# A change to a kernel

A Trainium2 kernel in Tile for eight cores. Each change is traced through the code before it is run; then its result is given, and at the end why.

## The inputs

From the reference program:

~~~python
D_MODEL = 1024
BATCH = 1
SEQ = 256
DEPTH = 2
HEAD_DIM = 64
N_ATTN_HEADS = D_MODEL // HEAD_DIM
N_DIFF_HEADS = N_ATTN_HEADS // 4
DIL_GROUPS = ((128, 1), (512, 4), (2048, 16))
HEADS_PER_DIL = (N_ATTN_HEADS - N_DIFF_HEADS) // len(DIL_GROUPS)
N_DIL_HEADS = HEADS_PER_DIL * len(DIL_GROUPS)
DIL_WIDTH = N_DIL_HEADS * HEAD_DIM
DIFF_QK_DIM = HEAD_DIM // 2
DIFF_QK_WIDTH = N_DIFF_HEADS * 2 * DIFF_QK_DIM
DIFF_V_WIDTH = N_DIFF_HEADS * HEAD_DIM
ATTN_IN_WIDTH = 3 * DIL_WIDTH + 2 * DIFF_QK_WIDTH + DIFF_V_WIDTH
ATTN_SPLITS = [DIL_WIDTH, 2 * DIL_WIDTH, 3 * DIL_WIDTH,
               3 * DIL_WIDTH + DIFF_QK_WIDTH, 3 * DIL_WIDTH + 2 * DIFF_QK_WIDTH]
BLOCK = 128
HGRN_HEADS = 8
HGRN_EXPAND = 128
HGRN_FORGET_DIM = HGRN_HEADS * HGRN_EXPAND
HGRN_VDIM = D_MODEL // HGRN_HEADS
HGRN_CHUNK = 64
HGRN_IN_WIDTH = 2 * HGRN_FORGET_DIM + 2 * D_MODEL
D_FF = 2816
N_EXPERTS = 8
TOP_K = 2
D_FF_EXPERT = 3584
N_EVEN = (DEPTH + 1) // 2
N_ODD = DEPTH // 2
def setup_float32(seed: int = 0) -> dict:
    key = jax.random.key(0)
    ks = iter(jax.random.split(key, 40))
    nrm = lambda shape, scale: jax.random.normal(next(ks), shape, F32) * scale
    gain = lambda shape: 1.0 + nrm(shape, 0.02)
    D, E, O = D_MODEL, N_EVEN, N_ODD
    return {
        "x": nrm((BATCH, SEQ, D), 1.0),
        "attn_norm": gain((E, D)),
        "attn_w_in": nrm((E, D, ATTN_IN_WIDTH), D ** -0.5),
        "dil_q_gain": gain((E, HEAD_DIM)),
        "dil_k_gain": gain((E, HEAD_DIM)),
        "diff_q_gain": gain((E, DIFF_QK_DIM)),
        "diff_k_gain": gain((E, DIFF_QK_DIM)),
        "diff_lambda_q1": nrm((E, DIFF_QK_DIM), 0.1),
        "diff_lambda_k1": nrm((E, DIFF_QK_DIM), 0.1),
        "diff_lambda_q2": nrm((E, DIFF_QK_DIM), 0.1),
        "diff_lambda_k2": nrm((E, DIFF_QK_DIM), 0.1),
        "diff_out_gain": gain((E, HEAD_DIM)),
        "attn_w_out": nrm((E, D, D), D ** -0.5),
        "ffn_norm": gain((E, D)),
        "ffn_w_gate": nrm((E, D, D_FF), D ** -0.5),
        "ffn_w_up": nrm((E, D, D_FF), D ** -0.5),
        "ffn_w_down": nrm((E, D_FF, D), D_FF ** -0.5),
        "hgrn_norm": gain((O, D)),
        "hgrn_w_in": nrm((O, D, HGRN_IN_WIDTH), D ** -0.5),
        "hgrn_lb_logits": nrm((DEPTH, HGRN_FORGET_DIM), 0.5),
        "hgrn_out_gain": gain((O, HGRN_VDIM)),
        "hgrn_w_out": nrm((O, D, D), D ** -0.5),
        "moe_norm": gain((O, D)),
        "moe_w_router": nrm((O, D, N_EXPERTS), D ** -0.5),
        "moe_w_gate": nrm((O, N_EXPERTS, D, D_FF_EXPERT), D ** -0.5),
        "moe_w_up": nrm((O, N_EXPERTS, D, D_FF_EXPERT), D ** -0.5),
        "moe_w_down": nrm((O, N_EXPERTS, D_FF_EXPERT, D), D_FF_EXPERT ** -0.5),
    }
def setup_float32(seed=0):
    import zlib
    import numpy as np
    out = dict(_drawn_inputs(seed))
    spreads = {}
    factors = {'dil_q_gain': 3.86,
     'dil_k_gain': 2.762,
     'diff_q_gain': 3.966,
     'diff_k_gain': 3.127,
     'diff_lambda_q1': 2.787,
     'diff_lambda_k1': 8.0,
     'diff_out_gain': 2.781,
     'hgrn_out_gain': 2.766,
     'ffn_norm': 3.067,
     'moe_norm': 3.418}
    for name, (base, spread) in spreads.items():
        noise = np.random.default_rng([zlib.crc32(name.encode()), seed]).standard_normal(out[name].shape)
        drawn = base * np.exp(spread * noise) if base else spread * noise
        out[name] = __import__('jax').numpy.asarray(drawn.astype(out[name].dtype))
    for name, factor in factors.items():
        out[name] = (out[name] * factor).astype(out[name].dtype)
    return out
def setup_inputs():
    return {k: jnp.asarray(v).astype(jnp.bfloat16) for k, v in setup_float32(0).items()}
~~~

## The kernel

This version passes the check below. Parts that the changes do not touch are left out, as marked.

~~~python
import contextlib
import math
import numpy as np
import ml_dtypes
import concourse.bass as bass
from concourse import mybir
from concourse.kernels.custom_comms.mesh import tile_mesh_allgather_device, tile_mesh_alltoall_device
F32 = mybir.dt.float32
F16 = mybir.dt.float16
BF = mybir.dt.bfloat16
I32 = mybir.dt.int32
U16 = mybir.dt.uint16
AF = mybir.ActivationFunctionType
ALU = mybir.AluOpType
AX = mybir.AxisListType
ALL = ("core_a", "core_b", "hbm")
RG = [list(range(8))]
EPS = 1e-6
LAM_INIT = 0.8 - 0.6 * math.exp(-0.3 * 0)
def input_shard_spec():
    return {
        "attn_w_out": (None, None, ALL),
# ... lines 23 to 35 left out
BIG = 1e30
def const_tables():
    slopes = 2.0 ** (-8.0 * (np.arange(16) + 1.0) / 16)
    par = np.zeros((8, 128, 16), np.float32)
    for r in range(8):
        h = r // 2
        for slot, hd in enumerate((h, 8 + h, 4 + h, 12 + h)):
            par[r, :, slot] = -slopes[hd]
        par[r, :, 4 + r] = 1.0
        par[r, :, 12] = 128.0 if r % 2 else 1e32
    c = np.arange(16)
    t = np.arange(256)
# ... lines 48 to 57 left out
    def __init__(self, base, size):
        self.o, self.end = base, base + size
    def __call__(self, nbytes):
        o = self.o
        self.o += (nbytes + 31) // 32 * 32
        assert self.o <= self.end, (self.o, self.end)
        return o
SZ = {F32: 4, F16: 2, BF: 2, I32: 4}
def kernel(tc, ins, outs):
# ... lines 67 to 73 left out
    TOTAL = P_SZ + X_SZ + E1_SZ + E2_SZ + GU_SZ
# ... lines 75 to 79 left out
    with tc.sbuf_pool(name="sb", bufs=1) as pool, nc.allow_low_precision("fp16 activations"), nc.allow_non_contiguous_dma("weights"), contextlib.ExitStack() as es, tc.manual_schedule(engines={mybir.EngineType.PE, mybir.EngineType.Activation, mybir.EngineType.DVE, mybir.EngineType.SP}):
        def T(b, name, shape, dt):
            n = SZ[dt]
            for s in shape[1:]:
                n *= s
            return pool.tile(shape, dt, name=name, offset=b(n))
# ... lines 86 to 155 left out
        def colload(t, c, ap, p0, n):
            g.dma_start(out=t[p0:p0 + n, c:c + 1], in_=ap.rearrange("o d -> d o"))
# ... lines 158 to 179 left out
        def wload(out_, in_, probe, units=4):
            todo.append((out_, in_, probe, units))
        def pump(upto=None, hold=None):
            while todo and (upto is None or issued[0] < upto):
                out_, in_, probe, units = todo.pop(0)
                nc.sync.dma_start(out=out_, in_=in_)
                probes.append((probe, units))
                issued[0] += 1
                while sum(u for _, u in probes) >= 16:
                    nc.sync.value_load(probes.pop(0)[0])
            if hold is not None:
                nc.sync.value_load(hold.bitcast(I32))
# ... lines 192 to 197 left out
        def kload(t, src, n):
            for h in range(4):
                wload(t[:, 2 * h:2 * h + 2, :], src.rearrange("(k p) f -> p k f", p=128)[:, 2 * h:2 * h + 2, :], t[0:1, 2 * h + 1, n - 2:n].bitcast(I32), 3 if n < 512 else 4)
        kload(wfg, ins["ffn_w_gate"][0], 352)
        kload(wfu, ins["ffn_w_up"][0], 352)
# ... lines 203 to 213 left out
        def load_gu(b):
            pair = []
            for j, src in enumerate((mg, mu)):
                t = pool.tile([128, 8, 512], BF, name=f"wgu{b}_{j}", offset=GU0 + (2 * b + j) * 8192)
                kload(t, src[:, b * 512:(b + 1) * 512], 512)
                pair.append(t)
            wgu.append(pair)
        wdn = []
        def load_dn(n):
            for i in range(len(wdn), len(wdn) + n):
                off = E20 + i * 2048 if i < 12 else E10 + (i - 12) * 2048 if i < 24 else GU0 + (i - 24) * 2048
                t = pool.tile([128, 4, 256], BF, name=f"wdn{i}", offset=off)
                f0, c0 = i % 7 * 512, i // 7 * 256
                wload(t[:], md[f0:f0 + 512, c0:c0 + 256].rearrange("(k p) d -> p k d", p=128), t[0:1, 3, 254:256].bitcast(I32))
                wdn.append(t)
        for b in range(4):
            load_gu(b)
# ... lines 231 to 240 left out
        wps = psW.tile([128, 256], F32, name="wps")
        def warm(n):
            for _ in range(n):
                nc.tensor.matmul(wps[:], lhsT=wz[:, 0:128], rhs=wz[:], start=True, stop=True)
        def table(func):
            s.activation(tdum[0:1, 1:2], tdum[0:1, 0:1], func)
# ... lines 247 to 250 left out
        with tc.psum_pool(name="psA", bufs=1, reuse_waits="tile") as ps:
# ... lines 252 to 266 left out
            for i in range(2):
                pt = ps.tile([128, 8, 128], BF, name=f"ptx{i}", tag=f"b{i}")
# ... lines 269 to 281 left out
            for i in range(2):
                s.activation(junk[:, 0:1024], xt[i][:], AF.Square, accum_out=ssx[:, bass.ds((ahalf if i == 0 else 1 - ahalf), 1)])
            bias = T(bA, "bias", [128, 4, 256], F32)
            ebt = T(bA, "ebt", [128, 2], F32)
            rsx = T(bA, "rsx", [128, 2], F32)
            s.activation(rsx[:], ssx[:], AF.Sqrt, scale=1.0 / 1024, bias=epsc[:])
            pq = ps.tile([128, 256], F32, name="pq", tag="b2")
            pk = [ps.tile([128, n], F32, name=f"pk{i}", tag=("b3", "b0", "b1")[i]) for i, n in enumerate((256, 128, 128))]
            pv = [ps.tile([128, 256], F32, name=f"pv{t}", tag=("b4", "b2")[t]) for t in range(2)]
            def proj(o, t, s0, s1, c0, first, last):
                for z, hx in enumerate((hi, lo)):
                    for k in range(8):
                        nc.tensor.matmul(o[:, c0:c0 + (s1 - s0) * 64], lhsT=hx[:, k, t * 128:(t + 1) * 128], rhs=wqkv[:, k, s0:s1, :], start=first and k + z == 0, stop=last and k + z == 8)
                        if s0 == 0 and z == 0:
                            warm(1)
            nst = [T(bA, f"nst{i}", [128, 5], F32) for i in range(3)]
            sqs = [T(bA, f"sqs{i}", [128, 256], F32) for i in range(2)]
            xn = [T(bA, f"xn{i}", [128, 256], F32) for i in range(3)]
            def norm(i, src, h0, h1, mid=lambda: None):
                c0, c1 = h0 * 64, (h1 * 64 if h1 < 5 else 256)
                sq = sqs[i % 2]
                n = nst[i]
# ... lines 304 to 327 left out
            def gains():
                v.tensor_copy(gqb[0:64, 1:2], gqb[0:64, 0:1])
                v.tensor_copy(gkb[0:64, 1:2], gkb[0:64, 0:1])
                v.tensor_scalar(gcol[:], gqb[:], 0.125, None, ALU.mult)
                v.tensor_copy(gk32[:], gkb[:])
                v.tensor_scalar(gcol[64:128, 1:2], gqb[64:128, 1:2], 32.0 ** -0.5, None, ALU.mult)
                v.tensor_tensor(gcol[:], gcol[:], gk32[:], ALU.mult)
            def mkbias(i):
                v.tensor_scalar(bias[:, i, :], dist[:], par[:, i:i + 1], None, ALU.mult)
# ... lines 337 to 339 left out
            pqT = ps.tile([128, 2, 128], F32, name="pqT", tag="b5")
# ... lines 341 to 352 left out
            def vproj(n):
                for t, z, k in vlist[:n]:
                    nc.tensor.matmul(pv[t][:], lhsT=(hi, lo)[z][:, k, t * 128:(t + 1) * 128], rhs=wqkv[:, k, 8:12, :], start=k + z == 0, stop=k + z == 8)
                del vlist[:n]
# ... lines 357 to 359 left out
            pkT = ps.tile([128, 2, 256], F32, name="pkT", tag="b6")
            def vscale(t):
                v.tensor_scalar(vs[:, t, :], pv[t][:], rsx[:, t:t + 1], None, ALU.mult)
# ... lines 363 to 369 left out
            sA = ps.tile([128, 512], F32, name="sA", tag="b0")
            sB = ps.tile([128, 256], F32, name="sB", tag="b3")
            sD = [ps.tile([128, 256], F32, name=f"sD{i}", tag=("b5", "b1")[i]) for i in range(2)]
# ... lines 373 to 395 left out
            Z = T(bA, "Z", [128, 3], F32)
# ... lines 397 to 416 left out
            pp4 = [ps.tile([128, 2, 128], F32, name=f"ppt{b}", tag=("b5", "b1", "b6", "b0")[b]) for b in range(4)]
            PT = T(Bump(hi_off, 4096), "PT", [128, 8, 128], F16)
            pm = [ps.tile([128, 128], F32, name=f"pm{f}", tag=("b3", "b4")[f]) for f in range(2)]
            pm2 = [None]
            pd = ps.tile([128, 128], F32, name="pd", tag="b2")
# ... lines 422 to 424 left out
            def pvm(b):
                f, g2 = b // 2, b % 2
                if b == 2:
                    pm2[0] = ps.tile([128, 128], F32, name="pm2", tag="b0")
                for t in range(2):
                    nc.tensor.matmul((pm2[0] if b == 2 else pm[f])[g2 * 64:(g2 + 1) * 64, :], lhsT=vs[:, t, b * 64:(b + 1) * 64], rhs=PT[:, 2 * b + t, :], start=t == 0, stop=t == 1)
            def ptm(b):
                for t in range(2):
                    o = (0, 512, 256)[b] + t * 128
                    nc.tensor.matmul(pp4[b][:, t, :], lhsT=Pm[:, o:o + 128], rhs=dg[:], start=True, stop=True)
# ... lines 435 to 458 left out
        def send_h(ph_, gc, h, hall, ss_in, upto):
# ... lines 460 to 462 left out
            pr = psS.tile([128, 2], F32, name="pssr", tag="prs")
# ... lines 464 to 472 left out
        def rstd_token(ss_in):
            v.tensor_reduce(rtok[:], ss_in[:].rearrange("p r t -> p t r"), AX.X, ALU.add)
            s.activation(rtok[:], rtok[:], AF.Sqrt, bias=epsc[:], scale=1.0 / 1024)
            v.reciprocal(rtok[:], rtok[:])
        def bcast_mm(ps_tile, col_, scr):
            v.tensor_copy(scr[:], col_[:].unsqueeze(2).to_broadcast([128, 2, 128]))
            for t in range(2):
                nc.tensor.matmul(ps_tile[:, t * 128:(t + 1) * 128], lhsT=scr[:, t, :], rhs=id32, start=True, stop=True)
# ... lines 481 to 493 left out
        if True:
            with tc.psum_pool(name="psO", bufs=1, reuse_waits="tile") as ps:
                po = ps.tile([128, 256], F32, name="po")
# ... lines 497 to 505 left out
            with tc.psum_pool(name="psF", bufs=1, reuse_waits="tile") as ps:
                FT = [(0, 128), (128, 128), (256, 96)]
# ... lines 508 to 514 left out
                prs = psS.tile([128, 256], F32, name="prs", tag="prs")
                pgt = []
                for i, (f0, fn) in enumerate(FT):
                    pg = [ps.tile([128, 256], F32, name=f"pg{i}{j}", tag=f"g{2 * (i % 2) + j}") for j in range(2)]
                    for j, w in enumerate((wfg, wfu)):
                        for k in range(8):
                            nc.tensor.matmul(pg[j][0:fn, :], lhsT=w[:, k, f0:f0 + fn], rhs=hallB[:, k, :], start=k == 0, stop=k == 7)
                        if i == 0 and j == 0:
                            bcast_mm(prs, rtok, rex)
                            s.activation(rstd[:], prs[:], AF.Copy)
                    t = gu[i % 2]
                    v.tensor_tensor(t[0][0:fn, :], pg[0][0:fn, :], rstd[0:fn, :], ALU.mult)
                    s.activation(sil[i % 2][0:fn, :], t[0][0:fn, :], AF.Silu)
                    v.tensor_tensor(t[1][0:fn, :], pg[1][0:fn, :], rstd[0:fn, :], ALU.mult)
                    v.tensor_tensor(hid[0:fn, i, :], sil[i % 2][0:fn, :], t[1][0:fn, :], ALU.mult)
                snd = T(bE2, "snd", [128, 8, 256], F16)
                pd2 = [ps.tile([128, 2, 256], F32, name=f"pd2{i}", tag=f"g{i}") for i in (2, 3, 0, 1)]
                def fdown(b, i0, i1):
                    for i in range(i0, i1):
                        for j in range(2):
                            f0, fn = FT[i]
                            d = 2 * b + j
                            nc.tensor.matmul(pd2[b][:, j, :], lhsT=wfd[0:fn, i, d * 128:(d + 1) * 128], rhs=hid[0:fn, i, :], start=i == 0 and j == 0, stop=i == 2 and j == 1)
                fdown(0, 0, 2)
                fdown(1, 0, 2)
# ... lines 540 to 551 left out
                pr2 = ps.tile([128, 256], F32, name="pr2", tag="g0")
# ... lines 553 to 557 left out
            with tc.psum_pool(name="psH", bufs=1, reuse_waits="tile") as ps:
# ... lines 559 to 568 left out
                pg2 = ps.tile([128, 128], F32, name="pg2", tag="t3")
# ... lines 570 to 576 left out
                prs = psS.tile([128, 256], F32, name="prs2", tag="prs")
                pp = {a: ps.tile([128, 256], F32, name=f"pp{a}", tag=f"pp{a}") for a in (1, 0, 3)}
# ... lines 579 to 581 left out
                def proj(a):
                    for k in range(8):
                        nc.tensor.matmul(pp[a][:], lhsT=whi[:, k, a, :], rhs=hallB[:, k, :], start=k == 0, stop=k == 7)
# ... lines 585 to 592 left out
                pvh = ps.tile([128, 2, 128], F32, name="pvh", tag="t1")
# ... lines 594 to 601 left out
                G = T(bH, "G", [128, 4, 2, 32], F32)
                R = T(bH, "R", [128, 4, 2, 32], F32)
# ... lines 604 to 618 left out
                def bc(t, b):
                    return t[:, :, b, 31:32].to_broadcast([128, 4, 32])
                KT = T(bH, "KT", [128, 4, 2, 32], F32)
                QT = T(bH, "QT", [128, 4, 2, 32], F32)
                QE = T(bH, "QE", [128, 4, 2, 32], F16)
                QV = T(bH, "QV", [128, 3, 64], F16)
                KS = T(bH, "KS", [128, 4, 2, 32], F16)
# ... lines 626 to 638 left out
                v.tensor_tensor(KT[:], k4, R[:], ALU.mult)
                v.tensor_tensor(KT[:, :, 0, :], KT[:, :, 0, :], bc(G, 0), ALU.mult)
                v.tensor_tensor(QT[:, :, 0, :], QT[:, :, 0, :], bc(R, 0), ALU.mult)
                v.tensor_tensor(KS[:].rearrange("p a b c -> p a (b c)"), KTf, G[:, :, 1, 31:32].to_broadcast([128, 4, 64]), ALU.mult)
                v.tensor_tensor(nrm[3][:], pp[3][:], rstd[:], ALU.mult)
                psc2 = ps.tile([128, 2, 64], F32, name="psc2", tag="t2")
                pks = ps.tile([128, 2, 128], F16, name="pks", tag="t3")
                for c in range(4):
                    nc.tensor.matmul(psc2[(c % 2) * 64:(c % 2) * 64 + 64, c // 2, :], lhsT=KTf[:, c, :], rhs=QTf[:, c, :], start=True, stop=True)
                for t in range(2):
                    nc.tensor.transpose(pks[:, t, :], KS[:].rearrange("p a b c -> p (a b c)")[:, t * 128:(t + 1) * 128], id16[:])
                kst = T(bH, "kst", [128, 2, 128], F16)
                s.activation(kst[:], pks[:], AF.Copy)
                s.activation(sig[3][:], nrm[3][:], AF.Sigmoid)
                table(AF.Sqrt)
                v.copy_predicated(PTm[:], cmask.rearrange("p (a b) -> p a b", a=2).bitcast(U16), psc2[:])
                S16 = T(bH, "S16", [128, 3, 128], F16)
                pka = ps.tile([128, 2, 128], F32, name="pka", tag="t1")
                pkb = ps.tile([128, 128], F32, name="pkb", tag="pp1")
                kvt = {0: pka[:, 0, :], 2: pka[:, 1, :], 1: pkb[:]}
                for c in (0, 2, 1):
                    r0 = (c % 2) * 64
                    nc.tensor.matmul(kvt[c], lhsT=kst[r0:r0 + 64, c // 2, :], rhs=vh[r0:r0 + 64, c // 2, :], start=True, stop=True)
                v.tensor_copy(S16[:, 2, :], pkb[:])
                v.tensor_copy(S16[:, 0:2, :], pka[:])
                po2 = [ps.tile([128, 2, 64], F32, name=f"po{i}", tag=("pp0", "t2")[i]) for i in range(2)]
                so = T(bH, "so", [128, 256], BF)
                so4 = so[:].rearrange("p (a b c) -> p a b c", a=2, b=2)
                for c in (0, 2, 1, 3):
                    r0 = (c % 2) * 64
                    nc.tensor.matmul(po2[c % 2][:, c // 2, :], lhsT=vh[r0:r0 + 64, c // 2, :], rhs=PTm[r0:r0 + 64, c // 2, :], start=c < 2, stop=False)
                for c, kv, qe in ((1, 0, QEf[:, 1, :]), (2, 1, QEf[:, 2, :]), (2, 0, QV[:, 0, :]), (3, 2, QEf[:, 3, :]), (3, 1, QV[:, 1, :]), (3, 0, QV[:, 2, :])):
                    nc.tensor.matmul(po2[c % 2][:, c // 2, :], lhsT=S16[:, (0, 2, 1)[kv], :], rhs=qe, start=False, stop=kv == 0 and c >= 2)
                s.activation(so4[:, :, 0, :], po2[0][:], AF.Square)
                s.activation(so4[:, :, 1, :], po2[1][:], AF.Square)
                warm(3)
                pso = ps.tile([128, 2], F32, name="pso", tag="t1")
                for t in range(2):
                    nc.tensor.matmul(pso[:, t:t + 1], lhsT=so[:, t * 128:(t + 1) * 128], rhs=onesb[:, 0:1], start=True, stop=True)
                warm(4)
                ro = T(bH, "ro", [128, 2], F32)
                s.activation(ro[:], pso[:], AF.Sqrt, bias=epsc[:], scale=1.0 / 128)
                sg = T(bH, "sg", [128, 256], F32)
                sg4, sig4 = (x_[:].rearrange("p (a b c) -> p a b c", a=2, b=2) for x_ in (sg, sig[3]))
                v.reciprocal(ro[:], ro[:])
                prb = ps.tile([128, 256], F32, name="prb", tag="pp1")
                bcast_mm(prb, ro, rex)
                for i in range(2):
                    v.scalar_tensor_tensor(sg4[:, :, i, :], sig4[:, :, i, :], col[:, 3:4], po2[i][:], ALU.mult, ALU.mult)
                os_ = T(bP, "os", [128, 256], F16)
                v.tensor_tensor(os_[:], sg[:], prb[:], ALU.mult)
                pump(64, os_[0:1, 0:2])
                tile_mesh_allgather_device(tc, hallA[:], os_[:], "R p f -> S p R f", replica_groups=RG, stream="a")
                load_dn(12)
                ph = ps.tile([128, 256], F32, name="ph", tag="t1")
                phT = [ps.tile([128, 128], F32, name=f"phT{t}", tag=("t2", "t3")[t]) for t in range(2)]
                pl = ps.tile([128, 2, 8], F32, name="pl", tag="pp0")
                hgT = hgs[:].rearrange("p (t d) -> p t d", t=2)
                plw = T(bP, "plw", [128, 18], F32)
                for t in range(2):
                    nc.tensor.matmul(phT[t][:], lhsT=hown[1][:, t * 128:(t + 1) * 128], rhs=id32, start=True, stop=False)
                nc.tensor.matmul(ph[:], lhsT=id32, rhs=hown[1][:], start=True, stop=False)
                def h2T(t):
                    for r in range(8):
                        nc.tensor.matmul(phT[t][:], lhsT=hallA[:, r, t * 128:(t + 1) * 128], rhs=who[:, r, :], start=False, stop=r == 7)
                warm(10)
                for r in range(8):
                    nc.tensor.matmul(ph[:], lhsT=who[:, r, :], rhs=hallA[:, r, :], start=False, stop=r == 7)
                v.tensor_scalar(hg32[:], ph[:], col[:, 2:3], None, ALU.mult)
                h2T(0)
                h2T(1)
                for t in range(2):
                    nc.tensor.matmul(pl[:, t, :], lhsT=hg32[:, t * 128:(t + 1) * 128], rhs=idw[:, 128:136], start=True, stop=True)
                v.tensor_tensor(hgT[:, 0, :], phT[0][:], g2row[:], ALU.mult)
                s.activation(rex[:, 0, :], phT[0][:], AF.Square, accum_out=plw[:, 16:17])
                v.tensor_tensor(hgT[:, 1, :], phT[1][:], g2row[:], ALU.mult)
                v.tensor_copy(plw[:, 0:16].rearrange("p (t e) -> p t e", t=2), pl[:])
                s.activation(rex[:, 1, :], phT[1][:], AF.Square, accum_out=plw[:, 17:18])
                for t in range(2):
                    s.activation(h3t[:, t, :], phT[t][:], AF.Copy)
            bM = Bump(X0, X_SZ)
            hidm = T(bM, "hidm", [128, 28, 256], BF)
            xe = [T(bM, f"xe{k}", [128, 2, 256], BF) for k in range(4)]
            sel_off = bM.o
            sel = T(bM, "sel", [128, 2, 256], BF)
            selg = T(bM, "selg", [128, 2, 256], BF)
            sg2 = T(bM, "sg2", [128, 2, 256], BF)
            hallT = hallB[:].rearrange("p (t r) d2 -> p t r d2", t=2).rearrange("p t r (q d) -> p t (r q) d", q=2)
            sst_.close()
            ps = sst_.enter_context(tc.psum_pool(name="psM", bufs=1, reuse_waits="tile"))
            pgs = [ps.tile([128, 2, 256], F32, name=f"pgm{i}") for i in range(4)]
            if True:
                pump(69, plw[0:1, 17:18])
                with tc.collective(replica_groups=RG, shared_outs=[hallT, L9[:]], sems=2, stream="b") as cc:
                    i0 = cc.remote_dma_broadcast_einops(L9[:], plw[:], remote_sem=cc.sems[0], repeat="R p f -> S p R f")
                    i1 = cc.remote_dma_broadcast_einops(hallT, hgT, remote_sem=cc.sems[1], repeat="R p t d -> S p t R d")
                    cc.wait_inc(cc.sems[0], i0, acquire=[L9[:]])
                    cc.wait_inc(cc.sems[1], i1, acquire=[hallT])
                pxr = [ps.tile([128, 2, 256], F32, name=f"pxr{i}", tag=f"r{i}") for i in range(2)]
                for p_ in pgs + pxr:
                    for j in range(2):
                        nc.tensor.matmul(p_[:, j, :], lhsT=wz[:, 0:128], rhs=wz[:], start=True, stop=True)
                lg = mm[:, 0:16].rearrange("p (t e) -> p t e", t=2)
                v.tensor_reduce(mm[:, 0:18], L9[:].rearrange("p r f -> p f r"), AX.X, ALU.add)
                s.activation(rtok[:], mm[:, 16:18], AF.Sqrt, bias=epsc[:], scale=1.0 / 1024)
                table(AF.Silu)
                pump()
                L = mm[:, 20:36].rearrange("p (a b) -> p a b", a=2)
                M8 = mm[:, 36:52].rearrange("p (a b) -> p a b", a=2)
                t16 = mm[:, 52:68].rearrange("p (a b) -> p a b", a=2)
                own, gate, rt, rtr = mm[:, 68:70], mm[:, 70:72], mm[:, 72:74], mm[:, 74:76]
                pos = mm[:, 76:79]
                v.tensor_tensor(t16, lg, par[:, 4:12].unsqueeze(1).to_broadcast([128, 2, 8]), ALU.mult)
                v.max(M8[:, 0, :], lg[:, 0, 0:8])
                v.tensor_reduce(own, t16, AX.X, ALU.add)
                v.max(M8[:, 1, :], lg[:, 1, 0:8])
                rtb = T(bP, "rtb", [128, 2], BF)
                v.tensor_tensor(rtb[:], own, M8[:, :, 1], ALU.is_ge)
                v.tensor_tensor(rt, own, M8[:, :, 1], ALU.is_ge)
                ppos = ps.tile([128, 4], F32, name="ppos", tag="tr")
                nc.tensor.matmul(ppos[:, 0:1], lhsT=triU, rhs=rtb[:, 0:1], start=True, stop=True)
                nc.tensor.matmul(ppos[:, 1:2], lhsT=onesb[:], rhs=rtb[:, 0:1], start=True, stop=False)
                nc.tensor.matmul(ppos[:, 1:2], lhsT=triU, rhs=rtb[:, 1:2], start=False, stop=True)
                nc.tensor.matmul(ppos[:, 2:3], lhsT=onesb[:], rhs=rtb[:, 0:1], start=True, stop=False)
                nc.tensor.matmul(ppos[:, 2:3], lhsT=onesb[:], rhs=rtb[:, 1:2], start=False, stop=True)
                v.reciprocal(rtok[:], rtok[:])
                v.tensor_tensor(rtr, rt, rtok[:], ALU.mult)
                v.tensor_scalar(cnti[:, 0:1], ppos[0:1, 2:3], 1.0, 256.0, ALU.max, ALU.min)
                v.tensor_copy(pos, ppos[:, 0:3])
                warm(8)
                one = nc.tensor.to_reg(1)
                for t in range(2):
                    v.tensor_scalar(sel[:, t, :], ctab[:, 128:384], pos[:, t:t + 1], rtr[:, t:t + 1], ALU.is_equal, ALU.mult)
                ve, vn = {}, {}
                for e in (v, s):
                    vn[e] = e.value_load(cnti[0:1, 0:1], min_val=1, max_val=256)
                    ve[e] = [e.shape_register(i) for i in range(2)]
                    e.move_shape(ve[e], [[(256, 2), (1, vn[e])], [(1, vn[e])]])
                nreg = nc.tensor.value_load(cnti[0:1, 0:1], min_val=1, max_val=256)
                sr, sr2 = [nc.tensor.shape_register(i) for i in range(2)]
                nc.tensor.move_shape([sr], [[(one, nreg), (one, one), (one, one), (one, one)]])
                for k2 in range(4):
                    pxe = pxr[k2] if k2 < 2 else pgs[k2]
                    for j in range(2):
                        k = 2 * k2 + j
                        for t in range(2):
                            nc.tensor.matmul(pxe[:, j, :].shape_from_register(sr), lhsT=hallT[:, t, k, :], rhs=sel[:, t, :].shape_from_register(sr), start=t == 0, stop=t == 1)
                    if k2 % 2 == 0:
                        v.tensor_copy(xe[k2][:].shape_from_register(ve[v][0]), pxe[:].shape_from_register(ve[v][0]))
                    else:
                        s.activation(xe[k2][:].shape_from_register(ve[s][0]), pxe[:].shape_from_register(ve[s][0]), AF.Copy)
                nc.tensor.move_shape([sr2], [[(one, ((nreg + 127) >> 8) * 127 + 1), (one, one), (one, one), (one, one)]])
                vw = {}
                for e in (v, s):
                    vw[e] = e.shape_register(2)
                    e.move_shape([vw[e]], [[(1, ((vn[e] + 127) >> 8) * 127 + 129)]])
                warm(3)
                v.tensor_tensor(mm[:, 80:82], M8[:, :, 0], M8[:, :, 1], ALU.add)
                v.scalar_tensor_tensor(mm[:, 82:84], own, 2.0, mm[:, 80:82], ALU.mult, ALU.subtract)
                v.tensor_tensor(mm[:, 82:84], mm[:, 82:84], rtok[:], ALU.mult)
                s.activation(gate, mm[:, 82:84], AF.Tanh, scale=0.5)
                v.tensor_scalar(gate, gate, 0.5, 0.5, ALU.mult, ALU.add)
                v.tensor_tensor(gate, gate, rt, ALU.mult)
                for t in range(2):
                    v.tensor_scalar(selg[:, t, :], ctab[:, 128:384], pos[:, t:t + 1], gate[:, t:t + 1], ALU.is_equal, ALU.mult)
        if True:
            NB = 4
            silm = [T(bP, f"silm{i}", [128, 256], BF) for i in range(2)]
            for t_ in silm:
                g.memset(t_[:], 0.0)
            for f in range(28):
                pg = pgs[f % NB]
                b, fo = f // 4, (f % 4) * 128
                order = [(j, k) for j in range(2) for k in range(8)] if f else [(j, 2 * k2 + i) for k2 in range(4) for j in range(2) for i in range(2)]
                for m, (j, k) in enumerate(order):
                    nc.tensor.matmul(pg[:, j, :].shape_from_register(sr), lhsT=wgu[b][j][:, k, fo:fo + 128], rhs=xe[k // 2][:, k % 2, :].shape_from_register(sr), start=m == 0 or (f > 0 and k == 0), stop=m == 15 or (f > 0 and k == 7))
                s.activation(silm[f % 2][:].shape_from_register(ve[s][1]), pg[:, 0, :].shape_from_register(ve[s][1]), AF.Silu)
                v.tensor_tensor(hidm[:, f, :], silm[f % 2][:], pg[:, 1, :], ALU.mult)
                if f == 3:
                    load_dn(4)
                    pump()
                    nc.tensor.matmul(wps[:, 0:8], lhsT=id16[:], rhs=hallA[:, 0, 0:8], start=True, stop=True)
                if f == 4:
                    for i in range(2):
                        v.tensor_scalar(idp[:, i, :], idb, par[:, 10 + i:11 + i], None, ALU.mult)
            pst = ps.tile([128, 2, 256], BF, name="pst", tag="tr")
            for t in range(2):
                for st in range(2):
                    nc.tensor.transpose(pst[:, st, t * 128:(t + 1) * 128], selg[:, t, st * 128:(st + 1) * 128], idb)
            v.tensor_copy(sg2[:], pst[:])
            PARTS = ((0, 1, 2, 3), (4, 5), (6, 7))
            bS = Bump(X0 + 14336, 4096)
            sndm = [T(bS, f"sndm{i}", [128, 8, 2, 16 * len(d_)], F16) for i, d_ in enumerate(PARTS)]
            bY = Bump(sel_off, 2048)
            yT = [T(bY, f"yT{i}", [128, 256], BF) for i in range(2)]
            ys = [T(bY, f"ys{i}", [128, 2, 128], BF) for i in range(2)]
            bR, bF = Bump(hallA_off, 4096), Bump(hallB_off, 4096)
            rcv = [T(bR, f"rcv{i}", [128, 8, 32 * len(d_)], F16) for i, d_ in enumerate(PARTS)]
            fin = [T(bF, f"fin{i}", [128, 2, 8, 16 * len(d_)], BF) for i, d_ in enumerate(PARTS)]
            fo_ = [T(bP, f"fo{i}", [128, 2, 16 * len(d_)], BF) for i, d_ in enumerate(PARTS)]
            for i in range(2):
                g.memset(yT[i][:], 0.0)
                g.memset(ys[i][:], 0.0)
            def down(d, f0=0, f1=28):
                py = pgs[d % 2][:, 0, :]
                for f in range(f0, f1):
                    nc.tensor.matmul(py.shape_from_register(sr), lhsT=wdn[d // 2 * 7 + f // 4][:, f % 4, d % 2 * 128:d % 2 * 128 + 128], rhs=hidm[:, f, :].shape_from_register(sr), start=f == 0, stop=f == 27)
                if f1 == 28:
                    if d == 7:
                        s.activation(yT[1][:].shape_from_register(ve[s][1]), py.shape_from_register(ve[s][1]), AF.Copy)
                    else:
                        v.tensor_copy(yT[d % 2][:].shape_from_register(ve[v][1]), py.shape_from_register(ve[v][1]))
            ptrs = [ps.tile([128, 2, 128], F32, name=f"ptr{i}", tag=("tr", "r1")[i]) for i in range(2)]
            for p_ in ptrs:
                nc.tensor.matmul(p_[:, 1, :], lhsT=wz[:, 0:128], rhs=wz[:, 0:128], start=True, stop=True)
            def wide(ap, st):
                return ap.shape_from_register(sr2) if st else ap
            def slotmajor(d):
                ptr = ptrs[d % 2]
                for st in range(2):
                    nc.tensor.matmul(wide(ptr[:, st, :], st), lhsT=yT[d % 2][:, st * 128:(st + 1) * 128], rhs=wide(idb, st), start=True, stop=True)
                o_, i_ = [a[:].rearrange("p s j -> p (s j)").shape_from_register(vw[v if d == 7 else s]) for a in (ys[d % 2], ptr)]
                if d == 7:
                    v.tensor_copy(o_, i_)
                else:
                    s.activation(o_, i_, AF.Copy)
            def residual(d):
                for t in range(2):
                    nc.tensor.matmul(pgs[2 + d % 2][:, 0, t * 128:(t + 1) * 128], lhsT=idp[:, d - 6, :], rhs=h3t[:, t, :], start=t == 0, stop=False)
            def scatter(d):
                psc3 = pgs[2 + d % 2]
                i = 0 if d < 4 else d // 2 - 1
                ns = 8 // len(PARTS[i])
                s0 = (d - PARTS[i][0]) * ns
                o = sndm[i][:, s0:s0 + ns, :, :]
                P_ = [psc3[:, 0, t * 128:(t + 1) * 128] for t in range(2)]
                for t in range(2):
                    for st in range(2):
                        nc.tensor.matmul(wide(P_[t], st), lhsT=sg2[:, st, t * 128:(t + 1) * 128], rhs=wide(ys[d % 2][:, st, :], st), start=d < 6 and st == 0, stop=(d < 6 or t == 1) and st == 1)
                if d < 6:
                    for t in range(2):
                        v.scalar_tensor_tensor(o[:, :, t, :], h3t[:, t, :].rearrange("p (s j) -> p s j", s=ns), par[:, 4 + d:5 + d], P_[t].rearrange("p (s j) -> p s j", s=ns), ALU.mult, ALU.add)
                else:
                    o_, i_ = o.rearrange("p s t j -> p t s j"), psc3[:, 0, :].rearrange("p (t s j) -> p t s j", t=2, s=ns)
                    if d == 6:
                        v.tensor_copy(o_, i_)
                    else:
                        s.activation(o_, i_, AF.Copy)
            def send(i):
                tile_mesh_alltoall_device(tc, rcv[i][:], sndm[i][:].rearrange("p s t j -> p s (t j)"), replica_groups=RG, stream=f"x{i}")
            def finish(i):
                n = 32 * len(PARTS[i])
                pr3 = ps.tile([128, 128], F32, name="pr3", tag="r0")
                for r in range(8):
                    nc.tensor.matmul(pr3[:, 0:n], lhsT=id16[:], rhs=rcv[i][:, r, :], start=r == 0, stop=r == 7)
                v.tensor_copy(fo_[i][:].rearrange("p t j -> p (t j)"), pr3[:, 0:n])
                tile_mesh_allgather_device(tc, fin[i][:], fo_[i][:], "R p t j -> S p t R j", replica_groups=RG, stream=f"y{i}")
                c0, c1 = PARTS[i][0] * 128, (PARTS[i][-1] + 1) * 128
                nc.sync.dma_start(out=out[0].rearrange("(t p) d -> p t d", p=128)[:, :, c0:c1], in_=fin[i][:].rearrange("p t r j -> p t (r j)"))
            for d in range(6):
                down(d)
                if d >= 1:
                    slotmajor(d - 1)
                if 2 <= d < 5:
                    scatter(d - 2)
            down(6, 0, 16)
            scatter(3)
            send(0)
            slotmajor(5)
            scatter(4)
            down(7, 0, 16)
            scatter(5)
            send(1)
            down(6, 16, 24)
            down(7, 16, 20)
            down(6, 24, 28)
            down(7, 20, 28)
            residual(6)
            slotmajor(6)
            residual(7)
            slotmajor(7)
            scatter(6)
            scatter(7)
            send(2)
            for i in range(3):
                finish(i)
            sst_.close()
~~~

## The check

Each version is built for the chip and then run in the instruction-level simulator with its race detector on. The run must end, and the outputs must be finite and agree with the reference within bounds. A version can fail by a data race, a semaphore race, a deadlock, NaN or inf, wrong values, a read of memory that it has not written, or a refusal by the build. The simulator fills memory that was never written with NaN and refuses most reads of bytes that still belong to an earlier tile. Tile gives a tile its slot at its first write; tiles of one tag take their slots in the order in which the code first writes them, while other ready work may be reordered; a deadlock over slots is found when the kernel is built.

## Change 1, to the kernel above

~~~diff
--- before.py
+++ after.py
@@ -836,9 +836,10 @@
             rcv = [T(bR, f"rcv{i}", [128, 8, 32 * len(d_)], F16) for i, d_ in enumerate(PARTS)]
             fin = [T(bF, f"fin{i}", [128, 2, 8, 16 * len(d_)], BF) for i, d_ in enumerate(PARTS)]
             fo_ = [T(bP, f"fo{i}", [128, 2, 16 * len(d_)], BF) for i, d_ in enumerate(PARTS)]
-            for i in range(2):
-                g.memset(yT[i][:], 0.0)
-                g.memset(ys[i][:], 0.0)
+            ys.append(xe[0][:, 0, :].rearrange("p (s j) -> p s j", s=2))
+            yi = [0, 1, 0, 2, 0, 1, 0, 1]
+            for t_ in (*yT, *ys):
+                g.memset(t_[:], 0.0)
             def down(d, f0=0, f1=28):
                 py = pgs[d % 2][:, 0, :]
                 for f in range(f0, f1):
@@ -857,7 +858,7 @@
                 ptr = ptrs[d % 2]
                 for st in range(2):
                     nc.tensor.matmul(wide(ptr[:, st, :], st), lhsT=yT[d % 2][:, st * 128:(st + 1) * 128], rhs=wide(idb, st), start=True, stop=True)
-                o_, i_ = [a[:].rearrange("p s j -> p (s j)").shape_from_register(vw[v if d == 7 else s]) for a in (ys[d % 2], ptr)]
+                o_, i_ = [a[:].rearrange("p s j -> p (s j)").shape_from_register(vw[v if d == 7 else s]) for a in (ys[yi[d]], ptr)]
                 if d == 7:
                     v.tensor_copy(o_, i_)
                 else:
@@ -874,7 +875,7 @@
                 P_ = [psc3[:, 0, t * 128:(t + 1) * 128] for t in range(2)]
                 for t in range(2):
                     for st in range(2):
-                        nc.tensor.matmul(wide(P_[t], st), lhsT=sg2[:, st, t * 128:(t + 1) * 128], rhs=wide(ys[d % 2][:, st, :], st), start=d < 6 and st == 0, stop=(d < 6 or t == 1) and st == 1)
+                        nc.tensor.matmul(wide(P_[t], st), lhsT=sg2[:, st, t * 128:(t + 1) * 128], rhs=wide(ys[yi[d]][:, st, :], st), start=d < 6 and st == 0, stop=(d < 6 or t == 1) and st == 1)
                 if d < 6:
                     for t in range(2):
                         v.scalar_tensor_tensor(o[:, :, t, :], h3t[:, t, :].rearrange("p (s j) -> p s j", s=ns), par[:, 4 + d:5 + d], P_[t].rearrange("p (s j) -> p s j", s=ns), ALU.mult, ALU.add)
@@ -895,24 +896,16 @@
                 tile_mesh_allgather_device(tc, fin[i][:], fo_[i][:], "R p t j -> S p t R j", replica_groups=RG, stream=f"y{i}")
                 c0, c1 = PARTS[i][0] * 128, (PARTS[i][-1] + 1) * 128
                 nc.sync.dma_start(out=out[0].rearrange("(t p) d -> p t d", p=128)[:, :, c0:c1], in_=fin[i][:].rearrange("p t r j -> p t (r j)"))
-            for d in range(6):
-                down(d)
-                if d >= 1:
-                    slotmajor(d - 1)
-                if 2 <= d < 5:
-                    scatter(d - 2)
-            down(6, 0, 16)
-            scatter(3)
-            send(0)
-            slotmajor(5)
-            scatter(4)
-            down(7, 0, 16)
-            scatter(5)
-            send(1)
-            down(6, 16, 24)
-            down(7, 16, 20)
-            down(6, 24, 28)
-            down(7, 20, 28)
+            after = {(2, 0): [(slotmajor, 0)], (2, 1): [(slotmajor, 1), (scatter, 0)], (2, 2): [(scatter, 1)],
+                     (4, 0): [(slotmajor, 2)], (4, 1): [(slotmajor, 3), (scatter, 2)],
+                     (6, 0): [(slotmajor, 4)], (6, 1): [(slotmajor, 5), (scatter, 4)],
+                     (6, 3): [(scatter, 3), (send, 0)], (6, 4): [(scatter, 5), (send, 1)]}
+            for d in (0, 2, 4, 6):
+                for c in range(7):
+                    down(d, 4 * c, 4 * c + 4)
+                    down(d + 1, 4 * c, 4 * c + 4)
+                    for fn, i in after.get((d, c), ()):
+                        fn(i)
             residual(6)
             slotmajor(6)
             residual(7)
~~~

### Trace

1. Hunks in order.
- Hunk 1: appends a third element to `ys`, a view of `xe[0][:, 0, :]` reshaped to [128, 2, 128] BF. It adds `yi = [0, 1, 0, 2, 0, 1, 0, 1]`. The GpSimd memsets become one loop over `yT[0..1]` and `ys[0..2]`.
- Hunk 2: `slotmajor(d)` writes `ys[yi[d]]` instead of `ys[d % 2]`.
- Hunk 3: `scatter(d)` reads `ys[yi[d]]`.
- Hunk 4: the down loop runs in pairs (d, d+1) over seven chunks of four f. The `slotmajor`, `scatter` and `send` calls come from `after`. Buffers: `pgs[0..3]`, `ptrs`, `yT`, `ys`, `sndm[0..1]`.

2. Chunk loop. For d = 0, c = 0: `down(0,0,4)` writes `pgs[0][:, 0, :]` with start at f = 0, then `down(1,0,4)` writes `pgs[1][:, 0, :]`. At c = 6, `f1 == 28`, stop is set at f = 27 and the copy to `yT[0]`, then `yT[1]`, is issued. Do two open groups clear each other's has_written bits? Each `pgs` tile is 2 × 256 × 4 = 2048 bytes, one bank, and the Trainium skill's PSUM page confines a start's clearing to that bank and the written quadrants. The two groups lie in different banks. Weight index `d // 2 * 7 + f // 4` runs 0..6 for pair 0 and 21..27 for pair 6, all of which `load_dn` covers (12 + 12 + 4 by its offsets; one call is among lines left out, if there). No clash here.

3. Order of the inserted calls.
- Pair 2: slotmajor 0; slotmajor 1, scatter 0; scatter 1.
- Pair 4: slotmajor 2; slotmajor 3, scatter 2.
- Pair 6: slotmajor 4; slotmajor 5, scatter 4; scatter 3, send 0; scatter 5, send 1.
- Each `yT` is consumed by its slotmajor before the next pair's c = 6 copy overwrites it: `yT[1]` from down(1) is read at (2,1) and rewritten by down(3) at (2,6).
- Sends: `sndm[0]` needs scatters 0..3, issued before `send(0)`; `sndm[1]` needs 4 and 5, before `send(1)`.

Values in the `ys` buffers: scatter 3 comes after slotmajor 5, which uses `ys[1]`, so d = 3 gets `ys[2]`. Slotmajor 4 rewrites `ys[0]` after scatter 2. By index alone, every scatter finds its own data.

4. `pgs[2]` and `pgs[3]`: scatter 0, 2, 4 use `pgs[2]`; scatter 1, 3, 5 use `pgs[3]`. Each has a DVE evacuation before the next matmul in that tile, and tracked dependencies order them. Residual 6 and 7 come after both. This closes.

5. Legality of the new operand. The view is SBUF, BF, 256 contiguous elements in a row, the same shape as `ys[0]`. GpSimd may memset it, ScalarE may write it and TensorE may read it as rhs. The memset gives values to both halves before any wide read. Its earlier readers are the gate/up matmuls through f = 27; the memset writes through the same tile name `xe[0]`, so the write-after-read is tracked. The value side is sound up to this point.

6. Who owns those bytes? Question: does anything else occupy `xe[0]` during the down phase?
- `bM = Bump(X0, X_SZ)`: `hidm` takes 28 × 256 × 2 = 14336 bytes. Then `xe[k]` takes 2 × 256 × 2 = 1024 bytes each, so `xe[0]` is X0+14336..15360.
- `bS = Bump(X0 + 14336, 4096)`: `sndm[0]` is [128, 8, 2, 64] F16 = 2048 bytes, X0+14336..16384. It covers `xe[0]` and `xe[1]` entirely.
- `ys[2]` is the first 512 bytes of `xe[0]`. One s of `sndm[0]` is 2 × 64 × 2 = 256 bytes, so `ys[2]` coincides with s = 0 and 1, precisely the block that `scatter(0)` writes (`ns = 8 // 4 = 2`, `s0 = 0`).

In the kernel before the change, `xe[0]` had its last access at f = 27 of the expert loop, so `sndm[0]` could take the bytes at its first write. The change adds later accessors to `xe[0]`: the memset, the ACT copy of `slotmajor(3)`, and the matmuls of `scatter(3)`.

7. First write of `sndm[0]`. It is the `v.scalar_tensor_tensor` of `scatter(0)`, at (2, 1). The slot of `sndm[0]` is assigned there, and it requires the release of `xe[0]`, which depends on all accessors of `xe[0]`. Those include `slotmajor(3)` at (4, 1) and `scatter(3)` at (6, 3).

Can those complete before the DVE instruction of `scatter(0)`? `tc.manual_schedule(engines={... DVE ...})` fixes program order on PE, Activation, DVE and SP.
- The ACT copy of `slotmajor(3)` needs its matmul into `ptrs[1]`.
- That matmul reads `yT[1]` as written by `down(3)`, that is `v.tensor_copy(yT[d % 2]...)` at (2, 6).
- That copy is on DVE, behind the `scatter(0)` instruction at (2, 1).
So `scatter(0)` on DVE waits for the release of `xe[0]`, which waits for `slotmajor(3)`, which waits for a DVE copy queued after `scatter(0)`. The chain closes on itself.

8. Second chain, same tile: `scatter(3)` matmuls overwrite `pgs[3]`, last read by the DVE evacuation of `scatter(1)`, also behind `scatter(0)` on DVE. Again a cycle. Neither depends on timing or on how many tokens are routed.

9. Might the bytes simply be shared, giving wrong values? Then `slotmajor(3)` would overwrite the `scatter(0)` result before `send(0)`. Ownership is taken at a tile's first write, however, so the wait for `xe[0]` is met earlier, and slot deadlocks are found at build.

10. Remaining places: `yi[6] = 0` and `yi[7] = 1` match the old `d % 2`; `residual` and `send(2)` are untouched. `sndm[1]` and `sndm[2]` lie over `xe[2]` and `xe[3]`, which gain no new accessor.

11. Forecast: the one certain fault is the use of `xe[0]` as a `ys` buffer beneath `sndm[0]`. The first write of `sndm[0]` in `scatter(0)` waits for accesses that come later on the same ordered engines. A slot deadlock is expected at build; the value corruption of step 9 would only follow were that wait absent.

Verdict before the run: it deadlocks (chance of passing: 4 in 100).

### Result

The version deadlocked.

~~~text
concourse.bass_interp.DeadlockException: Deadlock detected!
Tile sndm0_2135 (needed by I-2244, InstTensorScalarPtr from kernel.py::881) is waiting for a slot of tag 'offset=40416 bytes=2048 bufs=1 align_bytes=32' of pool 'sb' (bufs=1); live tiles on the bytes of that tag's free slots: xe0_1309.
If tiles on the same bytes must be live at the same time, give one of them other bytes, for example with offset= or a larger ring window.
Core 0, ins I-2245, InstTensorScalarPtr from kernel.py::881 deadlocked waiting for instruction I-2244, InstTensorScalarPtr from kernel.py::881 to start in instruction I-2245
Core 0, ins I-2258, InstTensorScalarPtr from kernel.py::881 deadlocked waiting for instruction I-2245, InstTensorScalarPtr from kernel.py::881 to start in instruction I-2258
Core 0, ins I-2288, InstTensorCopy from kernel.py::851 deadlocked waiting for instruction I-2259, InstTensorScalarPtr from kernel.py::881 to start in instruction I-2288
Core 0, ins I-2293, InstTensorCopy from kernel.py::851 deadlocked waiting for instruction I-2288, InstTensorCopy from kernel.py::851 to start in instruction I-2293
Core 0, ins I-2294, InstMatmult from kernel.py::846 deadlocked waiting for instruction I-2288, InstTensorCopy from kernel.py::851 to complete in instruction I-2294
Core 0, ins I-2295, InstMatmult from kernel.py::846 deadlocked waiting for instruction I-2294, InstMatmult from kernel.py::846 to start in instruction I-2295
Core 0, ins I-2296, InstMatmult from kernel.py::846 deadlocked waiting for instruction I-2295, InstMatmult from kernel.py::846 to start in instruction I-2296
Core 0, ins I-2298, InstMatmult from kernel.py::846 deadl
~~~

## Trying a fix

Steps 6 and 7 found this fault: I-2244 is the first write of sndm0_2135 in `scatter(0)`, and the 2048 bytes at offset 40416 still hold live xe0_1309. The third buffer needs 512 bytes that no later tile takes; `silm[0]` is idle after f = 26 and fits exactly.

~~~diff
--- before.py
+++ after.py
@@ -837,5 +837,5 @@
             fin = [T(bF, f"fin{i}", [128, 2, 8, 16 * len(d_)], BF) for i, d_ in enumerate(PARTS)]
             fo_ = [T(bP, f"fo{i}", [128, 2, 16 * len(d_)], BF) for i, d_ in enumerate(PARTS)]
-            ys.append(xe[0][:, 0, :].rearrange("p (s j) -> p s j", s=2))
+            ys.append(silm[0][:].rearrange("p (s j) -> p s j", s=2))
             yi = [0, 1, 0, 2, 0, 1, 0, 1]
             for t_ in (*yT, *ys):
~~~

`xe[0]` again ends with the expert loop, so `scatter(0)` can give `sndm[0]` its bytes. `silm[0]` is 256 BF elements, its last gate read precedes the down phase, and no printed tile overlays it, so no space is added. The memset waits for that read by tracked dependency. The remaining risk is the reordered down, scatter and send sequence, which the deadlock kept from running; its buffer and bank order holds when recounted. Chance of passing: 90 in 100.

The patched version passed the check.

The run confirms that with `silm[0]` as the third buffer the slot wait is gone and the reordered down loop passes; the patched version was not run on a chip. The patch cures the fault for the check and gives up no part of the change. It adds a second zeroing of `silm[0]`, ordered after its last read at f = 26. That no other tile lies on those bytes rests partly on the left-out base of `bP`.

## Why change 1 failed

The rule stated for Tile decides the case: a tile takes its slot at its first write, so `sndm[0]` needs every access of the tile already on its bytes to be finished. The ACT copy of `slotmajor(3)` into the view of `xe[0]` is one of those accesses. It needs, through `yT[1]` and a PE matmul, the DVE copy of `down(3)`, and DVE, held in program order, reaches that copy only after the first write of `sndm[0]` in `scatter(0)`. In the starting kernel the same overlap was harmless because `xe[0]` was last read at f = 27, before any scatter.

On a chip. The build stops while the instructions are being ordered, so no program exists and nothing reaches a chip.

The trace in hindsight. The forecast was right. Step 7 decided it, after step 6 found `sndm[0]` on the bytes of `xe[0]`. Step 2 rested on a left-out line for the remaining `load_dn` call, since only 12 + 4 of the 28 tiles are loaded in printed calls; the patched version passes with those weight reads unchanged. The result leaves step 8's second cycle unconfirmed, as the message breaks off before any `scatter(3)` instruction. Step 9's overwritten values are not run. Neither remains once `xe[0]` is out of `ys`.

To carry over. When a change reuses an old tile as scratch, list every later tile placed on its bytes by offset, and check that every access of the scratch can finish before the first write of that later tile, following data dependencies across the engines as well as the order of each manually ordered queue.
